# A change to a kernel

A Trainium2 kernel in raw Bass. Each change is traced through the code before it is run; then its result is given, and at the end why.

## The inputs

From the reference program:

~~~python
D_MODEL = 1024
BATCH = 1
SEQ = 256
DEPTH = 1
GRID_W = 64
MEM_LEN = 256
MEM_HEADS = 4
MEM_HEAD_DIM = 128
HEAD_DIM = 64
NA_HEADS = 8
NA_WIN_ROWS = 8
NA_WIN_COLS = 16
DIL_GROUPS = ((128, 1), (512, 4), (2048, 16))
DIL_HEADS_PER_GROUP = 4
DIL_HEADS = DIL_HEADS_PER_GROUP * len(DIL_GROUPS)
DIL_BLOCK = 128
T5_BUCKETS = 32
T5_MAX_DIST = 1024
N_EXPERTS = 32
TOP_K = 4
D_FF = D_MODEL
SWIGLU_ALPHA = 1.702
SWIGLU_LIMIT = 7.0
MOE_BLOCK = 128
RMS_EPS = 1e-6
NEG_INF = -1e30
N_BRANCH = 3
WIDTH_A = NA_HEADS * HEAD_DIM
WIDTH_B = DIL_HEADS * HEAD_DIM
WIDTH_B_OUT = DIL_HEADS_PER_GROUP * HEAD_DIM
WIDTH_C = MEM_HEADS * MEM_HEAD_DIM
IN_COLS = 3 * WIDTH_A + 3 * WIDTH_B + WIDTH_C + N_BRANCH * D_MODEL
kernel_name = "hybrid_gated_na_dilated_mem_moe_encoder"
_drawn_inputs = setup_inputs
def setup_inputs(seed: int = 0) -> dict:
    key = jax.random.key(seed)
    ks = jax.random.split(key, 24)
    f32 = jnp.float32
    nrm = lambda k, shape, s: jax.random.normal(k, shape, f32) * s
    L = DEPTH
    return {
        "x": nrm(ks[0], (BATCH, SEQ, D_MODEL), 1.0),
        "mem": nrm(ks[1], (BATCH, MEM_LEN, D_MODEL), 1.0),
        "attn_norm_g": 1.0 + nrm(ks[2], (L, D_MODEL), 0.02),
        "mem_norm_g": 1.0 + nrm(ks[3], (L, D_MODEL), 0.02),
        "w_in": nrm(ks[4], (L, D_MODEL, IN_COLS), D_MODEL ** -0.5),
        "w_mem_kv": nrm(ks[5], (L, D_MODEL, 2 * WIDTH_C), D_MODEL ** -0.5),
        "na_rpb": nrm(ks[6], (L, NA_HEADS, 2 * NA_WIN_ROWS - 1, 2 * NA_WIN_COLS - 1), 0.2),
        "t5_rel_bias": nrm(ks[7], (T5_BUCKETS, DIL_HEADS), 0.2),
        "w_branch_a": nrm(ks[8], (L, WIDTH_A, D_MODEL), WIDTH_A ** -0.5),
        "w_branch_b": nrm(ks[9], (L, WIDTH_B_OUT, D_MODEL), WIDTH_B_OUT ** -0.5),
        "w_branch_c": nrm(ks[10], (L, WIDTH_C, D_MODEL), WIDTH_C ** -0.5),
        "w_out": nrm(ks[11], (L, D_MODEL, D_MODEL), D_MODEL ** -0.5),
        "ffn_norm_g": 1.0 + nrm(ks[12], (L, D_MODEL), 0.02),
        "router_w": nrm(ks[13], (L, D_MODEL, N_EXPERTS), D_MODEL ** -0.5),
        "router_b": nrm(ks[14], (L, N_EXPERTS), 0.01),
        "expert_w_gate_up": nrm(ks[15], (L, N_EXPERTS, D_MODEL, 2 * D_FF), D_MODEL ** -0.5),
        "expert_b_gate_up": nrm(ks[16], (L, N_EXPERTS, 2 * D_FF), 0.02),
        "expert_w_down": nrm(ks[17], (L, N_EXPERTS, D_FF, D_MODEL), D_FF ** -0.5),
        "expert_b_down": nrm(ks[18], (L, N_EXPERTS, D_MODEL), 0.02),
        "final_norm_g": 1.0 + nrm(ks[19], (D_MODEL,), 0.02),
    }
def setup_inputs(seed=0):
    import zlib
    import numpy as np
    out = dict(_drawn_inputs(seed))
    spreads = {}
    factors = {'mem_norm_g': 5.021,
     'expert_b_gate_up': 5.124,
     'expert_b_down': 5.932,
     'final_norm_g': 8.055,
     'na_rpb': 2.867,
     't5_rel_bias': 6.426,
     'router_b': 3.416}
    for name, (base, spread) in spreads.items():
        noise = np.random.default_rng([zlib.crc32(name.encode()), seed]).standard_normal(out[name].shape)
        drawn = base * np.exp(spread * noise) if base else spread * noise
        out[name] = __import__('jax').numpy.asarray(drawn.astype(out[name].dtype))
    for name, factor in factors.items():
        out[name] = (out[name] * factor).astype(out[name].dtype)
    return out
~~~

## The kernel

This version passes the check below. Parts that the changes do not touch are left out, as marked.

~~~python
import math
from contextlib import ExitStack
import numpy as np
# ... lines 4 to 9 stand in the diff
AX_X = mybir.AxisListType.X
P = 128
D = 1024
KC = D // P
S = 256
T = S // P
MEM = 256
GRID_W, WIN_COLS, WIN_ROWS = 64, 16, 8
NA_HEADS, HD = 8, 64
DIL = (1, 4, 16)
DIL_WINDOW = (128, 512, 2048)
GROUP_HEADS = 4
DIL_HEADS = GROUP_HEADS * len(DIL)
MEM_HEADS, MEM_HD = 4, 128
T5_BUCKETS, T5_MAX_DIST = 32, 1024
EXPERTS, TOP_K = 32, 4
ALPHA, LIMIT, EPS = 1.702, 7.0, 1e-6
NEG = -1e30
SENTINEL = -3e38
REPLACED = -3.2e38
NO_SLOT = 4096.0
# ... lines 31 to 38 stand in the diff
IMG = 3 * P
SLOTS_W = 256
FRONT = ([("mem", i) for i in range(4)] + [("in", i) for i in (15, 16)] + [("in", i) for i in range(15)]
         + [("in", i) for i in range(17, 21)] + [("branch_a", 0), ("branch_a", 1)]
         + [("in", i) for i in range(25, 29)] + [("branch_c", 0), ("branch_c", 1)]
         + [("in", i) for i in range(21, 25)] + [("branch_b", 0)] + [("out", i) for i in range(4)])
NF = len(FRONT)
# ... lines 46 to 55 stand in the diff
           15: MEM_HD ** -0.5, 16: MEM_HD ** -0.5}
GATE_BRANCH = {**{i: (0, i - 17) for i in range(17, 21)}, **{i: (1, i - 25) for i in range(25, 29)},
               **{i: (0, i - 21) for i in range(21, 25)}}
def image_rows(u):
    kind, j, g = UNITS[u]
    return 2 * j if kind == "A" else NA_HEADS + g * GROUP_HEADS + 2 * j
def unit_blocks(u):
    kind, j, g = UNITS[u]
    if kind == "A":
# ... lines 65 to 70 stand in the diff
    w_in = t["w_in"].rearrange("l (k p) c -> (l p) k c", p=P)
    w_mem = t["w_mem_kv"].rearrange("l (k p) c -> (l p) k c", p=P)
    w_out = t["w_out"].rearrange("l (k p) c -> (l p) k c", p=P)
    w_br = {b: t[f"w_{b}"].rearrange("l (k p) c -> (l p) k c", p=P) for b in ("branch_a", "branch_b", "branch_c")}
# ... lines 75 to 77 left out
    na_rows = t["na_rows"]
    t5_scratch = nc.dram_tensor("t5_scratch", [DIL_HEADS, REL], F32, kind="Internal").ap()
    with ExitStack() as ctx:
        def sb(name, shape, dt=F32):
# ... lines 82 to 90 stand in the diff
        na_mask = sb("na_mask", [P, GRID_W])
        g_rows = sb("g_rows", [3 * KC, P])
        g_cols = sb("g_cols", [P, 4 * KC])
# ... lines 94 to 115 stand in the diff
            if len(dims) == 3:
                return flat.rearrange("p (a b c) -> p a b c", a=dims[0], b=dims[1])
# ... lines 118 to 136 stand in the diff
            place[0] += int(np.prod(dims))
            return area(at, *dims)
        brow = moe(2 * D)
        b_dn = moe(D)[0:EXPERTS, :]
        final_g = moe(D)
        iota = moe(D)
# ... lines 143 to 147 left out
        aT = moe(4, P)
# ... lines 149 to 152 left out
        keys = moe(T, EXPERTS + 4)
        okeys = moe(T, EXPERTS)
        count, extra, ends = moe(EXPERTS), moe(EXPERTS), moe(EXPERTS)
        tmp_a, tmp_b = moe(T, EXPERTS), moe(T, EXPERTS)
        ends_le = moe(MAX_OVERFLOW, EXPERTS)
# ... lines 158 to 164 stand in the diff
        ps = ctx.enter_context(nc.psum_tensor("ps", [P, 8, 512], F32))
        landed = [sem(f"landed{i}") for i in range(RING)]
        first_in, t5_in_done, consts_in = sem("first_in"), sem("t5_in_done"), sem("consts_in")
# ... lines 168 to 174 stand in the diff
        chunk_used = sem("chunk_used")
        gcols_ps, gcols_ok = sem("gcols_ps"), sem("gcols_ok")
        t5_ps, t5_copied = sem("t5_ps"), sem("t5_copied")
# ... lines 178 to 186 stand in the diff
        front_evac = sem("front_evac")
        scores_ready, scores_drained = sem("scores_ready"), sem("scores_drained")
        max_ready, exp_done, probs_ready = sem("max_ready"), sem("exp_done"), sem("probs_ready")
        probs_turned, pT_dve, pT_act = sem("probs_turned"), sem("pT_dve"), sem("pT_act")
        pv_done, out_evac = sem("pv_done"), sem("out_evac")
        merged_ready = sem("merged_ready")
        x1_ready = sem("x1_ready")
        router_ps, top_ready = sem("router_ps"), sem("top_ready")
        mask_ready, rank_ps, wsel_ready = sem("mask_ready"), sem("rank_ps"), sem("wsel_ready")
        wT_ps, wT_ok = sem("wT_ps"), sem("wT_ok")
        routed = sem("routed")
        P_ready, gathered, XT_ready = sem("P_ready"), sem("gathered"), sem("XT_ready")
        PW_ready, WT_ps, WT_ready = sem("PW_ready"), sem("WT_ps"), sem("WT_ready")
        gate_ready, gu_drained, sig_ready = sem("gate_ready"), sem("gu_drained"), sem("sig_ready")
        prod_ready, act_ready = sem("prod_ready"), sem("act_ready")
        aT_ps, aT_ready, y_ready, scattered = sem("aT_ps"), sem("aT_ready"), sem("y_ready"), sem("scattered")
        final_ready = sem("final_ready")
        dve_chain = sem("dve_chain")
        eps_ready = sem("eps_ready")
        block = ctx.enter_context(nc.Block())
# ... lines 207 to 213 stand in the diff
            dims = [list(d) for d in ap.ap]
            return bass.AP(ap.tensor, ap.offset, dims[:axis] + [[0, n]] + dims[axis:])
        def reversed_tiles(ap):
            dims = [list(d) for d in ap.ap]
            step, n = dims[-1]
            return bass.AP(ap.tensor, ap.offset + (P - 1) * step, dims[:-1] + [[P * step, n // P], [-step, P]])
        @block.sync
        def _(sp):
            sp.dma_start(mem_raw, t["mem"].rearrange("b (t p) d -> (b p) t d", p=P)).then_inc(mem_in, 16)
            sp.dma_start(ident[:], t["ident"]).then_inc(first_in, 16)
            sp.dma_start(g_rows[:], t["g_rows"]).then_inc(first_in, 16)
            for i in range(NF):
                if i == 1:
                    sp.dma_start(x[:], t["x"].rearrange("b (t p) d -> (b p) t d", p=P)).then_inc(x_in, 16)
                    sp.dma_start(t5_in[0:T5_BUCKETS, :], t["t5_rel_bias"]).then_inc(t5_in_done, 16)
                    sp.dma_start(t5_in[T5_BUCKETS:T5_BUCKETS + 3, :], t["group_of_head"]).then_inc(t5_in_done, 16)
                    sp.dma_start(onehot[:], t["bucket_onehot"]).then_inc(t5_in_done, 16)
                if i >= FRONT_RING:
                    sp.wait_ge(chunk_used, i - FRONT_RING + 1)
                kind, n = FRONT[i]
                dst = ring[:, i % FRONT_RING, :]
                if kind in ("mem", "in", "out"):
                    src = {"mem": w_mem, "in": w_in, "out": w_out}[kind][:, :, n * SLOTS_W:(n + 1) * SLOTS_W]
                    dst = dst.rearrange("p (k c) -> p k c", k=KC)
                elif kind == "branch_b":
                    src, dst = w_br[kind], dst.rearrange("p (k c) -> p k c", k=2)
# ... lines 240 to 250 stand in the diff
                        src = w_gu[bass.ds(e, 1), :, j, :].rearrange("o p c -> (o p) c")
                        dst = ring[:, r, :]
                    else:
                        src = w_dn[bass.ds(e, 1), :, 2 * (j - KC):2 * (j - KC) + 2, :].rearrange("o p k c -> (o p) k c")
                        dst = ring[:, r, :].rearrange("p (k c) -> p k c", k=2)
                    sp.dma_start(dst, src).then_inc(landed[r], 16)
            def first_lap(n):
                def wait_for(j):
                    c = EXPERT_CHUNKS * n + j
# ... lines 260 to 276 stand in the diff
                        sp.wait_ge(chunk_used, it * (4 * EXPERT_CHUNKS) + (NF + EXPERT_CHUNKS * q + j - RING + 1))
                    load_expert(it * 4 + q, it * 4 + q, EXPERT_CHUNKS * q, q % 2, wait_for)
            sp.wait_ge(routed, 1)
            n_over = sp.value_load(ovf[0:1, MAX_OVERFLOW:MAX_OVERFLOW + 1], min_val=0, max_val=MAX_OVERFLOW)
            with sp.If(0 < n_over):
                with sp.Fori(0, MAX_OVERFLOW) as b:
                    with sp.If(b < n_over):
                        e_b = sp.value_load(ovf[0:1, bass.ds(b, 1)], min_val=0, max_val=EXPERTS - 1)
                        def wait_for(j):
                            sp.wait_ge(chunk_used, b * EXPERT_CHUNKS + (NF + EXPERT_CHUNKS * (EXPERTS - 1) + j + 1))
                        load_expert(e_b, b + EXPERTS, 0, 0, wait_for)
            sp.wait_ge(final_ready, 1)
            sp.dma_start(t["out"].rearrange("b (t p) d -> (b p) t d", p=P), final).then_inc(out_saved, 16)
            sp.wait_ge(out_saved, 16)
        @block.gpsimd
# ... lines 292 to 317 stand in the diff
            last.then_inc(normed, 1)
        @block.tensor
        def _(pe):
            def mm(out, lhsT, rhs, start, stop, **kw):
                return nc.tensor.matmul(out, lhsT, rhs, start=start, stop=stop, **kw)
            def turn(src, m, first_bank):
                pe.wait_ge(normed, m + 1)
                for k in range(KC):
# ... lines 326 to 328 left out
                    if k % 2:
                        last.then_inc(turned, 1)
            pe.wait_ge(first_in, 32)
            nc.tensor.transpose(ps[:, 6, 0:3 * KC], g_rows[:], ident[0:3 * KC, 0:3 * KC]).then_inc(gcols_ps, 1)
            turn(mem_n, 0, 0)
            def head_scores(u):
                kind, j, g = UNITS[u]
                pe.wait_ge(front_evac, {"C": 6, "A": 12, "B": 21}[kind])
# ... lines 337 to 344 stand in the diff
                        if kind == "C":
                            h = 2 * j + hh
                            last = mm(out, qkT[:, 20 + h, tt * P:(tt + 1) * P], mkT[:, h, :], True, True)
                        else:
                            qb, kb, _ = unit_blocks(u)
                            rows = slice(64 * hh, 64 * hh + 64)
                            last = mm(out, qkT[rows, qb, tt * P:(tt + 1) * P], qkT[rows, kb, :], True, True)
                last.then_inc(scores_ready, 1)
            def turn_probs(u):
                pe.wait_ge(probs_ready, u + 1)
                if u == 0:
                    pe.wait_ge(t5_copied, 1)
# ... lines 357 to 365 left out
            def attend(u):
# ... lines 367 to 372 left out
                for kt in range(T):
                    for hh in range(2):
# ... lines 375 to 377 left out
                        _, _, vc = unit_blocks(u)
# ... lines 379 to 386 left out
                last.then_inc(pv_done, 1)
            def turn_x1(s):
                pe.wait_ge(front_evac, OUT0 + s + 1)
                for k in range(2):
                    for tt in range(T):
                        last = nc.tensor.transpose(ps[:, 2 + s, k * S + tt * P:k * S + (tt + 1) * P],
                                                   x[:, tt, (2 * s + k) * P:(2 * s + k + 1) * P], ident[:])
                last.then_inc(x1_turned, 1)
            def router_part(s):
                pe.wait_ge(x1T_dve if s % 2 else x1T_act, s // 2 + 1)
# ... lines 397 to 412 stand in the diff
                chunk = ring[:, i % FRONT_RING, :]
                prev_y = i and FRONT[i - 1][0].startswith("branch")
# ... lines 415 to 442 stand in the diff
                    first = {"branch_a": 0, "branch_c": 20, "branch_b": 8}[kind]
                    halves, kc = (2, 2) if kind == "branch_b" else (1, 4)
                    chunk = chunk.rearrange("p (k h c) -> p k h c", k=kc, h=halves)
                    for half in range(halves):
                        for tt in range(T):
# ... lines 448 to 454 stand in the diff
                    s = STEP_AFTER[i]
                    if s < NU:
                        head_scores(s)
                    if 0 <= s - TURN_LAG < NU:
# ... lines 459 to 461 left out
                if kind == "branch_b":
                    for half in range(2):
                        pe.wait_ge(merged_ready, half + 1)
                        for k in range(4 * half, 4 * half + 4):
# ... lines 466 to 468 left out
                            if k % 2:
                                last.then_inc(turned, 1)
            turn_x1(3)
            pe.wait_ge(consts_in, 80)
# ... lines 473 to 485 left out
            mm(ps[:, 7, 64:64 + EXPERTS], ones[:], mask[:, 1, :], False, True).then_inc(rank_ps, 1)
# ... lines 487 to 499 left out
            def expert(n, c, fills, wt_slot, bias_slot, bias_fill, xt, xt_fill, gather):
                def slot(j):
                    return ring_slot(c + j)
                def chunk_landed(j):
                    pe.wait_ge(landed[slot(j)], (fills + ((c + j) // RING + 1 + front_fills(slot(j)))) * 16)
                pe.wait_ge(brow_in[bias_slot], bias_fill)
# ... lines 506 to 510 left out
                for k in range(KC):
# ... lines 512 to 516 left out
                    last.then_inc(chunk_used, 1)
# ... lines 518 to 532 left out
                for j in range(KC, EXPERT_CHUNKS):
# ... lines 534 to 540 left out
                    last.then_inc(chunk_used, 1)
# ... lines 542 to 550 left out
            pe.wait_ge(late_in, 48)
# ... lines 552 to 587 left out
        def _(act):
            def square_sums(src, junk, m, before=None):
                for tt in range(T):
                    last = nc.scalar.activation(junk[:, tt, :], src[:, tt, :], ACT.Square, accum_out=sumsq[:, m, tt:tt + 1])
                last.then_inc(sq_done, 1)
# ... lines 593 to 615 stand in the diff
                act.wait_ge(max_ready, o + 1)
                for hh in range(2):
                    for tt in range(T):
                        p = scores[:, u % 4, hh, tt, :]
                        last = nc.scalar.activation(p, p, ACT.Exp, bias=neg_max[:, o, 2 * hh + tt:2 * hh + tt + 1],
# ... lines 621 to 628 stand in the diff
                        act.wait_ge(t5_saved, 16)
                    src = ps[:, i % 2, :].rearrange("p (t c) -> p t c", t=2)
                    if kind == "mem":
                        if n < 2:
                            e = nc.scalar.copy(mkT[:, 2 * n:2 * n + 2, :], src)
# ... lines 634 to 638 left out
                    elif n in QKT:
                        e = nc.scalar.mul(qkT[:, QKT[n]:QKT[n] + 2, :], src, Q_SCALE.get(n, 1.0))
                    elif n in V_COL:
                        e = nc.scalar.copy(v[:, :, V_COL[n]:V_COL[n] + 256], src)
                    else:
# ... lines 644 to 649 stand in the diff
                    if 0 <= u < NU:
                        act.wait_ge(probs_turned, u + 1)
                        if u >= 2:
                            act.wait_ge(pv_done, u - 1)
                        nc.scalar.copy(pT[:, u % 2, 1], ps[:, 7, :].rearrange("p (k q) -> p k q", k=2)).then_inc(pT_act, 1)
# ... lines 655 to 659 left out
                    if 0 <= u < NU and u == last_unit_of(OUTPUT_OF[u]):
                        kind_u, j, g = UNITS[u]
                        o = OUTPUT_OF[u]
                        act.wait_ge(pv_done, u + 1)
                        if kind_u == "C":
                            e = nc.scalar.copy(qkT[:, 20 + 2 * j:22 + 2 * j, :],
                                               ps[:, 4 + o % 2, :].rearrange("p (h q) -> p h q", h=2))
                        else:
# ... lines 668 to 674 stand in the diff
                    if c:
                        act.wait_ge(square_parts, c)
                    for tt in range(T):
                        last = nc.scalar.activation(sq_tmp[:, tt, :], x[:, tt, c * SLOTS_W:(c + 1) * SLOTS_W], ACT.Square,
# ... lines 679 to 689 left out
            nc.scalar.activation(rstd[:, 2, :], sumsq[:, 2, :], ACT.Sqrt, scale=1.0 / D, bias=eps[:, 0:1]).then_inc(std_ready, 1)
# ... lines 691 to 703 left out
            def expert(n, wt_slot, gathered_next):
                act.wait_ge(WT_ps, n + 2)
                nc.scalar.copy(WT[:, wt_slot, :], ps[:, 3, 0:S]).then_inc(WT_ready, 1)
# ... lines 707 to 709 left out
                act.wait_ge(chunk_used, NF + EXPERT_CHUNKS * (n + 1))
                nc.scalar.copy(y_sb, ps[:, 3, :]).then_inc(y_ready, 1)
# ... lines 712 to 725 left out
        def _(dve):
            vec = nc.vector
            links = [0]
            def link(i):
                links[0] += 1
                i.then_inc(dve_chain, 1)
                dve.wait_ge(dve_chain, links[0])
            def normalise(src, dst, m):
                dve.wait_ge(std_ready, m + 1)
                link(vec.reciprocal(rstd[:, m, :], rstd[:, m, :]))
# ... lines 736 to 751 stand in the diff
            vec.tensor_copy(g_cols[:, 0:3 * KC], ps[:, 6, 0:3 * KC]).then_inc(gcols_ok, 1)
# ... lines 753 to 760 stand in the diff
                if kind.startswith("branch"):
                    dve.wait_ge(chunk_used, i + 1)
                    dve.wait_ge(front_evac, i)
                    for half in range(2 if kind == "branch_b" else 1):
# ... lines 765 to 770 left out
                        else:
                            link(vec.tensor_tensor(g, g, y, ALU.mult))
                            last = vec.tensor_tensor(m, m, g, ALU.add)
                            if kind == "branch_b":
                                last.then_inc(merged_ready, 1)
                    if kind == "branch_b":
                        dve.wait_ge(merged_ready, 2)
                        last = vec.memset(b_tmp[:], 0.0)
                    last.then_inc(front_evac, 1)
                if kind == "out":
                    dve.wait_ge(chunk_used, i + 1)
# ... lines 782 to 784 left out
                    if n in (1, 3):
                        if n == 3:
                            dve.wait_ge(front_evac, NF)
# ... lines 788 to 796 left out
                if i in STEP_AFTER:
                    s = STEP_AFTER[i]
                    if s < NU:
                        kind_u, j, g = UNITS[s]
                        dve.wait_ge(scores_ready, s + 1)
# ... lines 802 to 810 stand in the diff
                            src = ps[:, 2:4, tt * S:(tt + 1) * S]
                            dst = scores[:, s % 4, :, tt, :]
                            if kind_u == "C":
                                last = vec.tensor_copy(dst, src)
                            else:
                                last = vec.tensor_tensor(dst, src, image[:, b, :, P - P * tt:P - P * tt + S], ALU.add)
                        last.then_inc(scores_drained, 1)
                        dve.wait_ge(scores_drained, s + 1)
# ... lines 819 to 821 left out
                        if s == last_unit_of(o):
# ... lines 823 to 825 left out
                            vec.tensor_scalar(neg_max[:, o, :], row_max[:, s, :], -1.0, None, ALU.mult).then_inc(max_ready, 1)
                    u = s - TURN_LAG
                    if 0 <= u < NU:
                        dve.wait_ge(probs_turned, u + 1)
                        if u >= 2:
                            dve.wait_ge(pv_done, u - 1)
                        vec.tensor_copy(pT[:, u % 2, 0], ps[:, 6, :].rearrange("p (k q) -> p k q", k=2)).then_inc(pT_dve, 1)
                    if s < NU and s == last_unit_of(OUTPUT_OF[s]):
# ... lines 834 to 840 left out
                        link(vec.reciprocal(inv_sum[:, o, :], total))
                        for w in range(NU):
                            if OUTPUT_OF[w] == o:
# ... lines 844 to 850 stand in the diff
            dve.wait_ge(std_ready, 3)
            vec.reciprocal(rstd[:, 2, :], rstd[:, 2, :]).then_inc(rstd_ready, 1)
            dve.wait_ge(parts_ps, 1)
            vec.tensor_copy(router_parts, ps[:, 6, 0:S]).then_inc(parts_in, 1)
# ... lines 855 to 861 left out
            vec.tensor_scalar(neg_top, top8[:, :, 0], -1.0, None, ALU.mult).then_inc(top_ready, 1)
# ... lines 863 to 871 left out
            vec.tensor_tensor(w_sel, prob_m, bcast(w_inv, 2, EXPERTS), ALU.mult).then_inc(wsel_ready, 1)
# ... lines 873 to 885 left out
            dve.wait_ge(late_in, 48)
            gather_matrix(0, BLK, iota[:, 0:BLK])
            keys_at[1] = slice(1, 2)
            gather_matrix(BLK, BLK, iota[:, 0:BLK]).then_inc(P_ready, 1)
            dve.wait_ge(wT_ps, 1)
            vec.tensor_copy(wT_sel, ps[0:EXPERTS, 1, 0:S]).then_inc(wT_ok, 1)
# ... lines 892 to 906 left out
            vec.tensor_copy(ovf[:, MAX_OVERFLOW:], ends[:, EXPERTS - 1:EXPERTS]).then_inc(routed, 1)
            def expert(n, key_tile, slots, e):
# ... lines 909 to 913 left out
                dve.wait_ge(chunk_used, NF + EXPERT_CHUNKS * n + KC)
# ... lines 915 to 918 left out
                vec.scalar_tensor_tensor(up_c, up_c, 1.0, gate_c, ALU.add, ALU.mult).then_inc(prod_ready, 1)
                dve.wait_ge(prod_ready, n + 1)
                dve.wait_ge(sig_ready, n + 1)
                vec.tensor_tensor(sig, up_c, sig, ALU.mult).then_inc(act_ready, 1)
                dve.wait_ge(aT_ps, n + 1)
                vec.tensor_copy(aT, ps[:, 2, :].rearrange("p (f s) -> p f s", f=4)).then_inc(aT_ready, 1)
# ... lines 925 to 936 left out
            with dve.If(0 < n_over):
                with dve.Fori(0, MAX_OVERFLOW) as b:
                    with dve.If(b < n_over):
# ... lines 940 to 943 left out
                        gather_matrix(0, BLK, slots).then_inc(P_ready, 1)
# ... lines 945 to 965 left out
def constants():
    rel = np.arange(REL) - (S - 1)
    onehot = np.zeros((T5_BUCKETS + 3, REL), np.float32)
    onehot[t5_bucket(rel), np.arange(REL)] = 1.0
# ... lines 970 to 984 left out
def kernel(**inputs):
# ... lines 986 to 992 left out
    rows = np.zeros((NA_HEADS, REL), rpb.dtype)
# ... lines 994 to 1004 left out
~~~

## The check

Each version is built for the chip and then run in the instruction-level simulator with its race detector on. The run must end, and the outputs must be finite and agree with the reference within bounds. A version can fail by a data race, a semaphore race, a deadlock, NaN or inf, wrong values, a read of memory that it has not written, or a refusal by the build. The simulator fills memory that was never written with NaN and refuses most reads of bytes that still belong to an earlier tile. The race detector takes semaphore waits and drains, with what follows from them, as order. Queue order serves between TensorE's matmuls and transposes, except in the row-tile case below; on another engine it does not order a compute instruction's write after an earlier compute instruction's read, whatever the distance. It also counts as data races, when nothing orders them, two engines on one PSUM bank and 32-partition quadrant, reads included; two matmuls from different row tiles of one tiling mode into one bank and quadrant; and two Pool instructions in which different Q7 cores both read or both write the same 16 partitions, the cores being counted from each operand's start partition. A wait on an engine's compute instruction covers its earlier compute instructions. Most reads of SBUF or PSUM bytes last written under another tensor's name are refused, padding included.

## Change 1, to the kernel above

~~~diff
--- before.py
+++ after.py
@@ -4,6 +4,7 @@
 import concourse.bass as bass
 from concourse import mybir
 F32 = mybir.dt.float32
+F32R = mybir.dt.float32r
 I32 = mybir.dt.int32
 ALU = mybir.AluOpType
 ACT = mybir.ActivationFunctionType
@@ -31,8 +32,12 @@
 BLK = 64
 CHUNK = 2048
 RING = 16
-FRONT_RING = 10
-SCORE_SLOTS = 2
+FRONT_RING = 6
+SPLIT_SLOT = 6
+SCORE_SLOT = 10
+FRONT_SLOT = 12
+FRONT_WORK = 19200
+IMAGES = 3
 EXPERT_CHUNKS = 12
 MAX_OVERFLOW = S * TOP_K // BLK
 REL = 2 * S
@@ -46,10 +51,14 @@
 OUT0 = NF - 4
 UNITS = [("C", 0, 0), ("C", 1, 0)] + [("A", j, 0) for j in range(4)] + [("B", j, g) for j in range(2) for g in range(3)]
 NU = len(UNITS)
+SPLITS = [i for i, (kind, _) in enumerate(FRONT) if kind in ("mem", "in", "out")]
 OUTPUT_OF = [0, 1, 2, 3, 4, 5, 6, 6, 6, 7, 7, 7]
 TURN_LAG, PV_LAG = 3, 4
 STEP_AFTER = {6: 0, 7: 1, 11: 2, 12: 3, 13: 4, 14: 5, 20: 6, 21: 7, 22: 8, 23: 9, 24: 10, 27: 11, 28: 12, 29: 13,
               30: 14, 31: 15}
+T5_STORE_AFTER = 11
+STEP_SLOT = {s: i for i, s in STEP_AFTER.items()}
+IMAGE_AFTER = {u: 9 if u < 2 + IMAGES else STEP_SLOT[u - IMAGES] + FRONT_RING for u in range(2, NU)}
 QKT = {0: 0, 1: 2, 2: 4, 3: 6, 6: 8, 7: 10, 8: 12, 9: 14, 10: 16, 11: 18, 15: 20, 16: 22}
 V_COL = {4: 0, 5: 256, 12: 512, 13: 768, 14: 1024}
 Q_SCALE = {0: HD ** -0.5, 1: HD ** -0.5, 6: HD ** -0.5, 7: HD ** -0.5, 8: HD ** -0.5,
@@ -65,6 +74,8 @@
         return j, 4 + j, 128 * j
     b = g * 2 + j
     return 8 + b, 14 + b, 512 + 128 * b
+def split_parts(h, w):
+    return ((h[0], w[0]), (h[1], w[0]), (h[0], w[1]))
 def last_unit_of(o):
     return max(u for u in range(NU) if OUTPUT_OF[u] == o)
 def build(nc, t):
@@ -82,9 +93,6 @@
             return ctx.enter_context(nc.sbuf_tensor(name, shape, dt))
         def sem(name):
             return ctx.enter_context(nc.semaphore(name))
-        FRONT0, MOE0 = (FRONT_RING + SCORE_SLOTS) * CHUNK, RING * CHUNK
-        arena = sb("arena", [P, FRONT0 + 20480])
-        ring = arena[:, 0:RING * CHUNK].rearrange("p (r c) -> p r c", r=RING)
         ident = sb("ident", [P, P])
         earlier = sb("earlier", [P, P])
         ones = sb("ones", [P, P])
@@ -94,22 +102,27 @@
         eps = sb("eps", [P, 1])
         x = sb("x_tokens", [P, T, D])
         xn = sb("x_normed", [P, T, D])
-        hT = sb("h_T", [P, KC, S])
+        hHL = sb("h_T_parts", [P, 2, KC, S], F32R)
+        h_at = nc.sbuf_base - 2 * KC * S * 4
         rw = sb("router_w_sb", [P, KC, EXPERTS])
         rb = sb("router_b_sb", [P, EXPERTS])
         stack4 = sb("stack4", [P, EXPERTS])
         sumsq = sb("sumsq", [P, 4, T])
         rstd = sb("rstd", [P, 4, T])
-        onehot = sb("onehot", [T5_BUCKETS + 3, REL])
-        t5_in = sb("t5_in", [T5_BUCKETS + 3, DIL_HEADS])
         row_max = sb("row_max", [P, NU, 4])
         neg_max = sb("neg_max", [P, 8, 4])
         exp_sum = sb("exp_sum", [P, NU, 4])
         inv_sum = sb("inv_sum", [P, 8, 4])
         b_tmp = sb("b_tmp", [P, 2, 4])
+        base = -(-nc.sbuf_base // 64) * 64
+        FRONT0, MOE0 = FRONT_SLOT * CHUNK, RING * CHUNK
+        arena = nc.alloc_sbuf_tensor_at("arena", [P, FRONT0 + FRONT_WORK], F32, offset=base)
+        ring = arena[:, 0:RING * CHUNK].rearrange("p (r c) -> p r c", r=RING)
+        def split_at(name, at, *dims):
+            return nc.alloc_sbuf_tensor_at(name, [P, *dims], F32R, offset=base + 4 * at)
         def area(off, *dims):
             n = int(np.prod(dims))
-            assert off + n <= FRONT0 + 20480
+            assert off + n <= FRONT0 + FRONT_WORK
             flat = arena[:, off:off + n]
             if len(dims) == 2:
                 return flat.rearrange("p (a b) -> p a b", a=dims[0])
@@ -118,19 +131,23 @@
             if len(dims) == 4:
                 return flat.rearrange("p (a b c d) -> p a b c d", a=dims[0], b=dims[1], c=dims[2])
             return flat
-        image = area(FRONT0, 4, 2, IMG)
-        pT = area(FRONT0 + 3072, 2, 2, 2, S)
-        qkT = area(FRONT0 + 5120, 24, S)
-        v = area(FRONT0 + 11264, T, 1280)
-        mkT = area(FRONT0 + 13824, MEM_HEADS, MEM)
-        mv = area(FRONT0 + 14848, T, MEM_HEADS * MEM_HD)
-        gates = area(FRONT0 + 15872, 2, T, D)
-        mem_raw = area(FRONT0 + 3072, T, D)
-        mem_n = area(FRONT0 + 15872, T, D)
-        t5_rows = area(FRONT0 + 15872, REL)[0:DIL_HEADS, :]
-        mT = area(FRONT0 + 15872 + 2048, KC, MEM)
-        scores = ring[:, FRONT_RING:FRONT_RING + SCORE_SLOTS, :].rearrange("p a (b h t k) -> p (a b) h t k", b=2, h=2, t=2)
-        XT = hT[:].rearrange("p k s -> p (k s)").rearrange("p (b k s) -> p b k s", b=2, k=KC)
+        image = area(FRONT0, IMAGES, 2, IMG)
+        pT = area(FRONT0 + 2304, 2, 2, 2, S)
+        qkT = area(FRONT0 + 4352, 24, S)
+        v = area(FRONT0 + 10496, T, 1280)
+        mkT = area(FRONT0 + 13056, MEM_HEADS, MEM)
+        mv = area(FRONT0 + 14080, T, MEM_HEADS * MEM_HD)
+        gates = area(FRONT0 + 15104, 2, T, D)
+        onehot = area(FRONT0 + 10496, REL)[0:T5_BUCKETS + 3, :]
+        t5_in = area(FRONT0 + 11008, DIL_HEADS)[0:T5_BUCKETS + 3, :]
+        mem_raw = area(FRONT0 + 2304, T, D)
+        mem_n = area(FRONT0 + 15104, T, D)
+        t5_rows = area(FRONT0 + 15104, REL)[0:DIL_HEADS, :]
+        hT = area(FRONT0 + 15104 + 2048, KC, S)
+        scores = ring[:, SCORE_SLOT:FRONT_SLOT, :].rearrange("p a (b h t k) -> p (a b) h t k", b=2, h=2, t=2)
+        wHL = split_at("w_parts", SPLIT_SLOT * CHUNK, 2, 2, CHUNK)
+        mHL = split_at("mem_T_parts", FRONT0 + 4352, 2, KC, MEM)
+        XT = nc.alloc_sbuf_tensor_at("gathered_T", [P, 2, KC, 2 * BLK], F32, offset=h_at)
         place = [MOE0]
         def moe(*dims):
             at = place[0]
@@ -158,7 +175,7 @@
         ovf_f = moe(MAX_OVERFLOW)
         wT_sel = moe(S)[0:EXPERTS, :]
         router_parts = moe(S)
-        sq_tmp = moe(T, SLOTS_W)
+        sq_tmp = aT.rearrange("p f s -> p (f s)").rearrange("p (t c) -> p t c", t=T)
         part_sums = moe(T, 4)
         final = xn[:]
         ovf = sb("ovf", [P, MAX_OVERFLOW + 1], I32)
@@ -168,7 +185,7 @@
         mem_in = sem("mem_in")
         x_in = sem("x_in")
         t5_saved = sem("t5_saved")
-        image_in = [sem(f"image_in{i}") for i in range(4)]
+        image_in = [sem(f"image_in{i}") for i in range(IMAGES)]
         late_in = sem("late_in")
         brow_in = [sem(f"brow_in{i}") for i in range(2)]
         out_saved = sem("out_saved")
@@ -178,9 +195,11 @@
         rstd_ready, x1T_act, x1T_dve, parts_ps, parts_in, square_parts = (
             sem("rstd_ready"), sem("x1T_act"), sem("x1T_dve"), sem("parts_ps"), sem("parts_in"), sem("square_parts"))
         x1_turned = sem("x1_turned")
+        high_ready, low_ready = sem("high_ready"), sem("low_ready")
+        act_chain = sem("act_chain")
         normed = sem("normed")
         turned = sem("turned")
-        hT_act, hT_dve = sem("hT_act"), sem("hT_dve")
+        hT_act, h_split = sem("hT_act"), sem("h_split")
         sums_ready = sem("sums_ready")
         sq_done, std_ready = sem("sq_done"), sem("std_ready")
         probs_exp = sem("probs_exp")
@@ -207,7 +226,7 @@
         def front_landed(eng, i):
             eng.wait_ge(landed[i % FRONT_RING], 16 * (i // FRONT_RING + 1))
         def ring_slot(c):
-            return (c + NF % FRONT_RING) % RING
+            return (c + SCORE_SLOT) % RING
         def front_fills(r):
             return len(range(r, NF, FRONT_RING)) if r < FRONT_RING else 0
         def bcast(ap, axis, n):
@@ -240,11 +259,24 @@
                 else:
                     src, dst = w_br[kind][:, :, n * 512:(n + 1) * 512], dst.rearrange("p (k c) -> p k c", k=4)
                 sp.dma_start(dst, src).then_inc(landed[i % FRONT_RING], 16)
-            def load_expert(e, n, c, bias_slot, wait_for, bias_before=0):
+                if i == T5_STORE_AFTER:
+                    sp.wait_ge(t5_copied, 1)
+                    sp.dma_start(t5_scratch, t5_rows).then_inc(t5_saved, 16)
+                    sp.wait_ge(t5_saved, 16)
+                for u in range(2, NU):
+                    if i != IMAGE_AFTER[u]:
+                        continue
+                    if u - 2 >= IMAGES:
+                        sp.wait_ge(scores_drained, u - IMAGES + 1)
+                    row = image_rows(u)
+                    rows, row = (na_rows, row) if row < NA_HEADS else (t5_scratch, row - NA_HEADS)
+                    sp.dma_start(image[:, (u - 2) % IMAGES], bass.AP(rows.tensor, row * REL, [[1, P], [REL, 2], [1, IMG]])
+                                 ).then_inc(image_in[(u - 2) % IMAGES], 16)
+            def load_expert(e, n, c, bias_slot, wait_for):
                 for j in range(EXPERT_CHUNKS):
                     r = ring_slot(c + j)
                     wait_for(j)
-                    if j == bias_before:
+                    if j == 0:
                         sp.dma_start(brow[64 * bias_slot:64 * bias_slot + 1, :], b_gu[0, bass.ds(e, 1), :]
                                      ).then_inc(brow_in[bias_slot], 16)
                     if j < KC:
@@ -260,17 +292,21 @@
                     r = ring_slot(c)
                     if j == 0 and n >= 2:
                         sp.wait_ge(chunk_used, NF + EXPERT_CHUNKS * (n - 2) + 1)
-                    if c == FRONT_RING - 2:
-                        sp.wait_ge(pv_done, NU)
-                        sp.wait_ge(merged_ready, 2)
-                        sp.wait_ge(chunk_used, OUT0)
                     if c >= RING:
                         sp.wait_ge(chunk_used, NF + c - RING + 1)
                     elif r < FRONT_RING:
                         sp.wait_ge(chunk_used, max(i for i in range(NF) if i % FRONT_RING == r) + 1)
+                    elif r < SCORE_SLOT:
+                        sp.wait_ge(chunk_used, NF)
                 return wait_for
+            sp.wait_ge(pv_done, NU)
+            sp.wait_ge(merged_ready, 2)
+            sp.wait_ge(chunk_used, OUT0)
+            sp.dma_start(b_dn, t["expert_b_down"].rearrange("l e c -> (l e) c")).then_inc(late_in, 16)
+            sp.dma_start(final_g, bass.AP(t["final_norm_g"].tensor, 0, [[0, P], [1, D]])).then_inc(late_in, 16)
+            sp.dma_start(iota, bass.AP(t["iota"].tensor, 0, [[0, P], [1, D]])).then_inc(late_in, 16)
             for e in range(4):
-                load_expert(e, e, EXPERT_CHUNKS * e, e % 2, first_lap(e), 0 if e else FRONT_RING - 2)
+                load_expert(e, e, EXPERT_CHUNKS * e, e % 2, first_lap(e))
             with sp.Fori(1, EXPERTS // 4) as it:
                 for q in range(4):
                     def wait_for(j):
@@ -292,26 +328,15 @@
         def _(pool):
             pool.wait_ge(mem_in, 16)
             pool.dma_start(na_mask[:], t["na_mask"]).then_inc(consts_in, 16)
-            pool.wait_ge(t5_copied, 1)
-            pool.dma_start(t5_scratch, t5_rows).then_inc(t5_saved, 16)
-            pool.wait_ge(t5_saved, 16)
-            for u in range(2, NU):
-                i = u - 2
-                if i >= 4:
-                    pool.wait_ge(scores_drained, u - 3)
-                row = image_rows(u)
-                rows, row = (na_rows, row) if row < NA_HEADS else (t5_scratch, row - NA_HEADS)
-                pool.dma_start(image[:, i % 4], bass.AP(rows.tensor, row * REL, [[1, P], [REL, 2], [1, IMG]])
-                               ).then_inc(image_in[i % 4], 16)
             pool.dma_start(earlier[:], t["earlier"]).then_inc(consts_in, 16)
             pool.dma_start(stack4[:], t["stack4"]).then_inc(consts_in, 16)
             pool.dma_start(rw[:], t["router_w"].rearrange("l (k p) e -> (l p) k e", p=P)).then_inc(consts_in, 16)
             pool.dma_start(rb[:], bass.AP(t["router_b"].tensor, 0, [[0, P], [1, EXPERTS]])).then_inc(consts_in, 16)
-            pool.wait_ge(merged_ready, 2)
-            pool.wait_ge(chunk_used, OUT0)
-            pool.dma_start(b_dn, t["expert_b_down"].rearrange("l e c -> (l e) c")).then_inc(late_in, 16)
-            pool.dma_start(final_g, bass.AP(t["final_norm_g"].tensor, 0, [[0, P], [1, D]])).then_inc(late_in, 16)
-            pool.dma_start(iota, bass.AP(t["iota"].tensor, 0, [[0, P], [1, D]])).then_inc(late_in, 16)
+            for m, i in enumerate(SPLITS):
+                front_landed(pool, i)
+                pool.wait_ge(high_ready, m + 1)
+                nc.gpsimd.tensor_tensor(wHL[:, m % 2, 1, :], ring[:, i % FRONT_RING, :], wHL[:, m % 2, 0, :].bitcast(F32),
+                                        ALU.subtract).then_inc(low_ready, 1)
             pool.wait_ge(rstd_ready, 1)
             for tt in range(T):
                 last = nc.gpsimd.tensor_scalar(xn[:, tt, :], x[:, tt, :], rstd[:, 2, tt:tt + 1], None, ALU.mult)
@@ -337,8 +362,7 @@
                 if u:
                     pe.wait_ge(scores_drained, u)
                 else:
-                    pe.wait_ge(hT_act, 8)
-                    pe.wait_ge(hT_dve, 8)
+                    pe.wait_ge(h_split, 8)
                 for tt in range(T):
                     for hh in range(2):
                         out = ps[:, 2 + hh, tt * S:(tt + 1) * S]
@@ -397,16 +421,24 @@
                 for k in range(2):
                     last = mm(ps[32 * s:32 * s + EXPERTS, 6, 0:S], rw[:, 2 * s + k, :], x1T[:, 2 * s + k, :], k == 0, k == 1)
                 return last
+            def products(i, w, h, weights_out):
+                for b in range(2):
+                    for k in range(KC):
+                        for a, (ha, wa) in enumerate(split_parts((0, 1), (0, 1))):
+                            if weights_out:
+                                lhsT, rhs = w[:, wa, k, b * P:(b + 1) * P], h[:, ha, k, :]
+                            else:
+                                lhsT, rhs = h[:, ha, k, b * P:(b + 1) * P], w[:, wa, k, :]
+                            last = mm(ps[:, i % 2, b * S:(b + 1) * S], lhsT, rhs, k == 0 and a == 0, k == KC - 1 and a == 2)
+                last.then_inc(chunk_used, 1)
             for i, (kind, n) in enumerate(FRONT):
                 if i == 0:
-                    pe.wait_ge(hT_act, 4)
-                    pe.wait_ge(hT_dve, 4)
-                if i == 2:
+                    pe.wait_ge(h_split, 4)
+                if i == 1:
                     pe.wait_ge(gcols_ok, 1)
                     turn(xn, 1, 4)
                 if i == 4:
-                    pe.wait_ge(hT_act, 8)
-                    pe.wait_ge(hT_dve, 8)
+                    pe.wait_ge(h_split, 8)
                     pe.wait_ge(t5_in_done, 48)
                     mm(ps[0:DIL_HEADS, 7, :], t5_in[:], onehot[:], True, True).then_inc(t5_ps, 1)
                 front_landed(pe, i)
@@ -415,28 +447,17 @@
                 if kind in ("mem", "in"):
                     if i >= 2:
                         pe.wait_ge(front_evac, i if prev_y else i - 1)
-                    chunk = chunk.rearrange("p (k c) -> p k c", k=KC)
-                    src = mT if kind == "mem" else hT
-                    if (kind == "mem" and n < 2) or (kind == "in" and n in QKT):
-                        for b in range(2):
-                            for k in range(KC):
-                                last = mm(ps[:, i % 2, b * S:(b + 1) * S], chunk[:, k, b * P:(b + 1) * P], src[:, k, :],
-                                          k == 0, k == KC - 1)
-                    else:
-                        for tt in range(T):
-                            for k in range(KC):
-                                last = mm(ps[:, i % 2, tt * S:(tt + 1) * S], src[:, k, tt * P:(tt + 1) * P], chunk[:, k, :],
-                                          k == 0, k == KC - 1)
+                    m = SPLITS.index(i)
+                    pe.wait_ge(low_ready, m + 1)
+                    products(i, wHL[:, m % 2].rearrange("p a (k c) -> p a k c", k=KC), mHL if kind == "mem" else hHL,
+                             (kind == "mem" and n < 2) or (kind == "in" and n in QKT))
                 elif kind == "out":
                     if i == OUT0:
-                        pe.wait_ge(hT_act, 12)
-                        pe.wait_ge(hT_dve, 12)
+                        pe.wait_ge(h_split, 12)
                     pe.wait_ge(front_evac, i if prev_y else i - 1)
-                    chunk = chunk.rearrange("p (k c) -> p k c", k=KC)
-                    for tt in range(T):
-                        for k in range(KC):
-                            last = mm(ps[:, i % 2, tt * S:(tt + 1) * S], hT[:, k, tt * P:(tt + 1) * P], chunk[:, k, :],
-                                      k == 0, k == KC - 1)
+                    m = SPLITS.index(i)
+                    pe.wait_ge(low_ready, m + 1)
+                    products(i, wHL[:, m % 2].rearrange("p a (k c) -> p a k c", k=KC), hHL, False)
                 else:
                     pe.wait_ge(front_evac, i)
                     pe.wait_ge(out_evac, {"branch_a": 6, "branch_c": 2, "branch_b": 8}[kind])
@@ -448,7 +469,8 @@
                             for k in range(kc):
                                 last = mm(ps[:, 2 * half + tt, :], qkT[:, first + k, tt * P:(tt + 1) * P],
                                           chunk[:, k, half, :], k == 0, k == kc - 1)
-                last.then_inc(chunk_used, 1)
+                if kind.startswith("branch"):
+                    last.then_inc(chunk_used, 1)
                 if i > OUT0:
                     turn_x1(i - OUT0 - 1)
                 if i in STEP_AFTER:
@@ -593,23 +615,37 @@
                 act.wait_ge(sq_done, (m if before is None else before - 1) + 1)
                 nc.scalar.activation(rstd[:, m, :], sumsq[:, m, :], ACT.Sqrt, scale=1.0 / D, bias=eps[:, 0:1]
                                      ).then_inc(std_ready, 1)
-            def hT_evac(dst, turn_no, gain):
-                for k in (2, 3, 6, 7):
+            links = [0]
+            def hT_evac(parts, turn_no, gain):
+                for k in (2, 6):
                     act.wait_ge(turned, 4 * turn_no + k // 2 + 1)
-                    bank = {0: 0, 1: 4, 2: 4, 3: 2}[turn_no] + k // 2
-                    src = ps[:, bank, (k % 2) * S:(k % 2 + 1) * S]
-                    if gain is None:
-                        i = nc.scalar.copy(dst[:, k, :], src)
-                    else:
-                        i = nc.scalar.mul(dst[:, k, :], src, g_cols[:, gain * KC + k:gain * KC + k + 1])
-                    i.then_inc(hT_act, 1)
+                    if turn_no and k == 2:
+                        act.wait_ge(h_split, 4 * turn_no)
+                    for kk in (k, k + 1):
+                        src = ps[:, {0: 0, 1: 4, 2: 4}[turn_no] + k // 2, (kk % 2) * S:(kk % 2 + 1) * S]
+                        if gain is None:
+                            last = nc.scalar.copy(hT[:, kk, :], src)
+                        else:
+                            last = nc.scalar.mul(hT[:, kk, :], src, g_cols[:, gain * KC + kk:gain * KC + kk + 1])
+                    last.then_inc(act_chain, 1)
+                    links[0] += 1
+                    act.wait_ge(act_chain, links[0])
+                    nc.scalar.copy(parts[:, 0, k:k + 2, :], hT[:, k:k + 2, :]).then_inc(hT_act, 1)
+            def high_part(m):
+                i = SPLITS[m]
+                front_landed(act, i)
+                if m >= 2:
+                    act.wait_ge(chunk_used, SPLITS[m - 2] + 1)
+                nc.scalar.copy(wHL[:, m % 2, 0, :], ring[:, i % FRONT_RING, :]).then_inc(high_ready, 1)
             act.wait_ge(eps_ready, 1)
             act.wait_ge(mem_in, 16)
             square_sums(mem_raw, mem_n, 0)
+            high_part(0)
             act.wait_ge(x_in, 16)
             square_sums(x, xn, 1)
             act.wait_ge(gcols_ok, 1)
-            hT_evac(mT, 0, 0)
+            hT_evac(mHL, 0, 0)
+            high_part(1)
             def exps(u):
                 kind, j, g = UNITS[u]
                 o = OUTPUT_OF[u]
@@ -621,8 +657,10 @@
                                                     accum_out=exp_sum[:, u, 2 * hh + tt:2 * hh + tt + 1])
                 last.then_inc(exp_done, 1)
             for i, (kind, n) in enumerate(FRONT):
-                if i == 2:
-                    hT_evac(hT, 1, 1)
+                if i == 1:
+                    hT_evac(hHL, 1, 1)
+                if i in SPLITS and SPLITS.index(i) + 2 < len(SPLITS):
+                    high_part(SPLITS.index(i) + 2)
                 if kind in ("mem", "in"):
                     act.wait_ge(chunk_used, i + 1)
                     if kind == "in" and n in GATE_BRANCH:
@@ -644,6 +682,8 @@
                         buf, c = GATE_BRANCH[n]
                         e = nc.scalar.activation(gates[:, buf, :, c * 256:(c + 1) * 256], src, ACT.Sigmoid)
                     e.then_inc(front_evac, 1)
+                if kind == "branch_b":
+                    hT_evac(hHL, 2, None)
                 if i in STEP_AFTER:
                     s = STEP_AFTER[i]
                     u = s - TURN_LAG
@@ -668,7 +708,6 @@
                             e = nc.scalar.copy(qkT[:, j + (8 if kind_u == "B" else 0), :].rearrange("p (t q) -> p t q", t=T),
                                                reversed_tiles(ps[:, 4 + o % 2, 0:S]))
                         e.then_inc(out_evac, 1)
-            hT_evac(hT, 2, None)
             for c in range(4):
                 if c < 3:
                     act.wait_ge(front_evac, OUT0 + c + 1)
@@ -736,16 +775,23 @@
                 for tt in range(T):
                     last = vec.tensor_scalar(dst[:, tt, :], src[:, tt, :], rstd[:, m, tt:tt + 1], None, ALU.mult)
                 last.then_inc(normed, 1)
-            def hT_evac(dst, turn_no, gain):
-                for k in (0, 1, 4, 5):
-                    dve.wait_ge(turned, 4 * turn_no + k // 2 + 1)
-                    bank = {0: 0, 1: 4, 2: 4, 3: 2}[turn_no] + k // 2
-                    src = ps[:, bank, (k % 2) * S:(k % 2 + 1) * S]
-                    if gain is None:
-                        i = vec.tensor_copy(dst[:, k, :], src)
+            def hT_evac(parts, turn_no, gain):
+                for k in (0, 2, 4, 6):
+                    if k % 4 == 0:
+                        dve.wait_ge(turned, 4 * turn_no + k // 2 + 1)
+                        for kk in (k, k + 1):
+                            src = ps[:, {0: 0, 1: 4, 2: 4}[turn_no] + k // 2, (kk % 2) * S:(kk % 2 + 1) * S]
+                            if gain is None:
+                                last = vec.tensor_copy(hT[:, kk, :], src)
+                            else:
+                                last = vec.tensor_scalar(hT[:, kk, :], src, g_cols[:, gain * KC + kk:gain * KC + kk + 1], None,
+                                                         ALU.mult)
+                        link(last)
+                        link(vec.tensor_copy(parts[:, 0, k:k + 2, :], hT[:, k:k + 2, :]))
                     else:
-                        i = vec.tensor_scalar(dst[:, k, :], src, g_cols[:, gain * KC + k:gain * KC + k + 1], None, ALU.mult)
-                    i.then_inc(hT_dve, 1)
+                        dve.wait_ge(hT_act, 2 * turn_no + (k + 2) // 4)
+                    vec.tensor_tensor(parts[:, 1, k:k + 2, :], hT[:, k:k + 2, :], parts[:, 0, k:k + 2, :].bitcast(F32),
+                                      ALU.subtract).then_inc(h_split, 1)
             vec.memset(eps[:], EPS).then_inc(eps_ready, 1)
             link(vec.memset(ones[:], 1.0))
             dve.wait_ge(gcols_ps, 1)
@@ -753,8 +799,8 @@
             normalise(mem_raw, mem_n, 0)
             normalise(x, xn, 1)
             dve.wait_ge(gcols_ok, 1)
-            hT_evac(mT, 0, 0)
-            hT_evac(hT, 1, 1)
+            hT_evac(mHL, 0, 0)
+            hT_evac(hHL, 1, 1)
             dve.wait_ge(t5_ps, 1)
             vec.tensor_copy(t5_rows, ps[0:DIL_HEADS, 7, :]).then_inc(t5_copied, 1)
             for i, (kind, n) in enumerate(FRONT):
@@ -802,9 +848,10 @@
                         if s >= 4:
                             dve.wait_ge(probs_turned, s - 3)
                         if kind_u != "C":
-                            b = (s - 2) % 4
-                            dve.wait_ge(image_in[b], 16 * ((s - 2) // 4 + 1))
+                            b = (s - 2) % IMAGES
+                            dve.wait_ge(image_in[b], 16 * ((s - 2) // IMAGES + 1))
                             if kind_u == "A":
+                                dve.wait_ge(consts_in, 80)
                                 im = image[:, b].rearrange("p h (r c) -> p (h r) c", c=GRID_W)
                                 link(vec.tensor_tensor(im, im, bcast(na_mask[:], 1, 2 * IMG // GRID_W), ALU.add))
                         for tt in range(T):
@@ -844,7 +891,7 @@
                                 p = scores[:, w % 4].rearrange("p h t k -> p (h t) k")
                                 vec.tensor_tensor(p, p, bcast(inv_sum[:, o, :], 2, S), ALU.mult).then_inc(probs_ready, 1)
                 if kind == "branch_b":
-                    hT_evac(hT, 2, None)
+                    hT_evac(hHL, 2, None)
             link(vec.memset(logits[:, :, EXPERTS:], SENTINEL))
             link(vec.memset(keys[:, :, EXPERTS:], -NO_SLOT))
             vec.memset(b_tmp[:], 0.0).then_inc(gu_drained, 1)
~~~

### Trace

1. Hunks in order.
 - Constants: F32R, `FRONT_RING` 10 to 6, `SPLIT_SLOT`, `SCORE_SLOT`, `FRONT_SLOT`, `FRONT_WORK`, `IMAGES`, `SPLITS`, `IMAGE_AFTER`, `split_parts`.
 - SBUF: arena moved last through `alloc_sbuf_tensor_at`; `hHL` replaces `hT`; `onehot` and `t5_in` enter the arena; areas are re-offset; `wHL`, `mHL`, `XT` are separately named overlays; `sq_tmp` shares `aT`.
 - Semaphores: three `image_in`, `high_ready`, `low_ready`, `act_chain`, `h_split`; `hT_dve` goes; `ring_slot` changes.
 - SP: takes the t5 store, images, late constants and new first-lap waits.
 - Pool: loses those and computes `wHL[..1..]`.
 - PE: `products` with three matmuls per k; turn 1 at i == 1.
 - ACT: `high_part`, new `hT_evac`, turn 2 moved into the loop.
 - DVE: new `hT_evac`, image slots modulo 3, a `consts_in` wait.

2. Layout. Ring slots 0-5 hold front chunks, 6-9 hold `wHL` (2·2·2048 = 8192 words, four slots), 10-11 hold scores, and FRONT0 is slot 12. Work area: image 0-2304, pT to 4352, qkT to 10496, v to 13056, mkT to 14080, mv to 15104, gates to 19200, equal to `FRONT_WORK`. No two of these overlap.

3. Space, in bytes per partition with 32-byte padding. Three 128-square tensors 1536, na_mask 256, g_rows 512, g_cols 128, eps 32, x and xn 16384, hHL 16384, rw 1024, rb and stack4 256, sumsq and rstd 64, statistics 672: 37248, a multiple of 64. Arena is 43776·4 = 175104, giving 212352; `ovf` adds 96, giving 212448. The usable space the Trainium skill gives is about 208 KiB, so it fits with about 400 to spare. The moe total includes lines left out and cannot be formed; `area` asserts it.

4. `ovf = sb("ovf", ...)` is allocated after the arena. Does it land on the arena's first bytes? That depends on whether `alloc_sbuf_tensor_at` advances `nc.sbuf_base`, which is not printed. This stays a risk, not a finding.

5. Overlay names. `wHL` is written by ACT (part 0) and Pool (part 1) and read as `wHL`. `mHL` is written in turn 0 and read by PE only for kind "mem". Its bytes (4352-8448) become qkT under the arena's name at i = 4, after ACT waits `chunk_used` 5. `XT` is written and read as `gathered_T` over `hHL`; `h_at` subtracts 2·8·256·4 = 16384, exactly hHL's size. Its writers are left out, but they follow routing, hence the out matmuls.

6. Is the split pipeline ordered? For m = 0: ACT `front_landed`, copy, `high_ready` 1; Pool waits 1, subtracts, `low_ready` 1; PE waits 1. For m = 2, ACT waits `chunk_used` 1, so PE has read slot 0 of `wHL`, and Pool before it. SP refills ring slot 0 for chunk 6 at `chunk_used` 1, which implies both ACT and Pool have finished with chunk 0. Last m = 36 (chunk 41) waits `SPLITS[34]+1` = 40. Closed by `pe.wait_ge(low_ready, m + 1)`. Pool's operands are all SBUF from partition 0, so its cores keep to their own partitions.

7. `hT_evac`. ACT increments `hT_act` twice a turn; DVE waits 2·turn + 1 at k = 2 and + 2 at k = 6, correct. `h_split` reaches 4, 8, 12, matching PE's waits. Does DVE in turn 1 overwrite `hT[0:2]` unordered after its turn-0 read? `turned` 5 comes from PE after PE waited `h_split` 4, so it is ordered. ACT has its own `h_split` 4·turn wait. For turn 2, `turned` 9 follows PE's wait on 8.

8. `hT` shares gates buffer 1 (17152-19200). Gates there are first written at i = 27 after `chunk_used` 28, behind PE's `h_split` 8. In turn 2 the last gate reads precede `merged_ready`, which precedes `turned`. Later moe writes follow chunk 38, behind `h_split` 12.

9. `onehot` and `t5_in` lie in v (10496-11020). PE reads them at i = 4; v is first written for chunk 10. `t5_rows` replaces `mem_n` after PE's turn 0, and gates buffer 0 waits `t5_saved`. `mem_raw` ends at 4352, where `mHL` starts.

10. PSUM. Turn 0 uses banks 0-3: DVE has 0 and 2, ACT 1 and 3. PE's chunk 0 into bank 0 waits `h_split` 4, which includes ACT's part. Turn 1 uses 4-7; bank 6's `g_cols` read is closed by `gcols_ok`. The t5 matmul into bank 7 follows `h_split` 8. In `products`, each half finishes its group before the other's start flag clears the bank, so no partial sum is lost.

11. Deadlock through SP's images. `IMAGE_AFTER`: units 2-4 at 9; 5-8 at 17, 18, 19, 20; 9-11 at 26, 27, 28. After 17, SP waits `scores_drained` 3, unit 2 at slot 11; chunk 17 itself needed `chunk_used` 12. Unit 5 is consumed at slot 14, but DVE waiting there does not stop PE or ACT before chunk 17 is issued. After 26, SP waits 7, unit 6 at slot 20; after 28, 9, unit 8 at slot 22. Each needs only images issued earlier.

12. ACT now waits ahead for landings. At i = 16 it wants chunk 18, behind image 5 (unit 2). At i = 23 it wants 27, behind image 9 (unit 6, slot 20). At i = 24 it wants 28, behind unit 7 at slot 21. At i = 27 it wants 29, behind unit 8. ACT has already done the exponentials those units depend on. At i = 10 it wants 12, behind `t5_copied`, which PE feeds at i = 4. At i = 36 it wants 39, needing `chunk_used` 34. No cycle.

13. Image data. Slot reuse waits `u - IMAGES + 1`, and DVE waits `16 * ((s - 2) // IMAGES + 1)`: units 2, 5, 8, 11 share slot 0 with 16, 32, 48, 64. The mask is covered by `consts_in` 80, from five Pool DMAs.

14. Expert laps. `ring_slot`: c 0-1 gives 10-11, 2-5 gives 12-15, 6-11 gives 0-5, 12-15 gives 6-9. The first two groups follow `pv_done` NU, `merged_ready` 2 and `chunk_used` 38, so scores, images, pT and qkT are dead. Slots 0-5 wait their last chunk, and 6-9 wait `chunk_used` NF. Each front slot has 42/6 = 7 fills, as `front_fills` counts. Four experts make 48 chunks, three laps, so the modular offset holds. `late_in` still totals 48, over regions dead by then.

15. `sq_tmp` on `aT`: 512 words each. ACT's squares precede `std_ready`, long before DVE's first `aT` copy behind `aT_ps`.

16. Values: high·high, low·high and high·low keep nearly fp32 accuracy; the bitcast reads the rounded high part, and operands of each matmul are both F32R.

17. Forecast: no printed line gives a fault. The riskiest new access is ACT's write of `wHL[:, m % 2, 0, :]` over operands of an earlier product, closed by `act.wait_ge(chunk_used, SPLITS[m - 2] + 1)`. Remaining doubt lies in `ovf` after the fixed-address arena and the unprinted moe total. A pass is expected.

Verdict before the run: it passes the check (chance of passing: 69 in 100).

### Result

The version failed with a data race.

~~~text
RaceCondition: Single-core race (core 0)
WRITE(ovf) without proper synchronization with prior op WRITE(arena_49) that updates landed0 to 128, but this WRITE only waited on landed0 >= 112. The prior op is SDMA packets on HWDGE queue of SP (qSPDynamicHW) engines 0,1,2,3,4,5,6,7,8,9,10,11,12,13,14,15 (#70 on engine 0).
Prior Instruction I-175 :  SP DMACopy wait:S[chunk_used]>=37 out=[dt.float32@arena_49_set:[[43776, 128], [1, 2048]]] in=[dt.float32@in_expert_w_gate_up_set+1572864:[[2048, 128], [1, 2048]]] queue=qSPDynamicHW mode=Copy oob_is_err=True cce_op=AluOpType.bypass single_packet=False ant_dge_precooked=True  update:S[landed0]+=16
Current Instruction I-4809 : DVE TensorCopy wait:S[dve_chain]>=83 out=[dt.int32@ovf_set:[[17, 128], [1, 16]]] in=[dt.float32@arena_49_set+42782:[[43776, 128], [1, 16]]]  update:S[dve_chain]++1
~~~

## Trying a fix

Step 4: `ovf`, allocated after the arena, lands on ring slot 0. DVE's I-4809 waited `landed0` 112, the seven front fills; SP's I-175, expert chunk 6, makes 128. A wait would still leave weights corrupted. The repair must give `ovf` its own bytes, before `base` is read.

~~~diff
--- before.py
+++ after.py
@@ -115,4 +115,5 @@
         inv_sum = sb("inv_sum", [P, 8, 4])
         b_tmp = sb("b_tmp", [P, 2, 4])
+        ovf = sb("ovf", [P, MAX_OVERFLOW + 1], I32)
         base = -(-nc.sbuf_base // 64) * 64
         FRONT0, MOE0 = FRONT_SLOT * CHUNK, RING * CHUNK
@@ -179,5 +180,4 @@
         part_sums = moe(T, 4)
         final = xn[:]
-        ovf = sb("ovf", [P, MAX_OVERFLOW + 1], I32)
         ps = ctx.enter_context(nc.psum_tensor("ps", [P, 8, 512], F32))
         landed = [sem(f"landed{i}") for i in range(RING)]
~~~

`base` now follows `ovf`: 37248 + 96 = 37344, rounded up to 37376; with the arena's 175104 the end is 212480, under about 208 KiB. `h_at` is taken earlier and does not move, and no semaphore count changes. The remaining risks are another allocation after the arena in a left-out line, and a fault in the expert phase that the first race hid. A pass is more likely than not. Chance of passing: 77 in 100.

The patched version passed the check.

The run bears out that `ovf` needed bytes of its own: the race is gone, and no further fault showed in the simulator; the patched version was not run on a chip. The patch cures the fault. It adds no wait and gives up no overlap and no part of the change, only 32 more bytes of space than the count in step 3, because `base` is rounded up to 37376.

## Why change 1 failed

An explicit placement by `alloc_sbuf_tensor_at` takes the address that it is given. The overlap that the run reported implies that it does not reserve those bytes from the ordinary allocator, so a later `sb` tensor can start inside the placed one. Before the change `arena` was itself an `sb` tensor, and the allocator kept `ovf` apart from it.

A chip would be harmed too: expert weights and the overflow list overwrite each other, and the Trainium skill's architecture page calls unsynchronised access to the same memory a real hazard.

The trace in hindsight. Step 4 asked exactly the right question, "Does it land on the arena's first bytes?", and then left it as "a risk, not a finding". Step 3 had already assumed the answer by adding `ovf` after the arena's 175104 bytes.

The printed code argued against that assumption. `split_at` puts `wHL` and `mHL` inside the arena, and `XT` goes at `h_at`, over `hHL`, so explicit placement is used as an overlay, not as a reservation. `base` and `h_at` both read `nc.sbuf_base` as the ordinary allocator's end, and after those calls one more printed `sb` remained. Following the suspicion to the slots of step 14 would have given this race. Step 17's "no printed line gives a fault" was therefore false: the late `ovf` line is printed.

Step 5 also errs: chunk 4 writes `qkT` blocks 20 and 21, from word 9472 of the work area, beyond `mHL`, which ends at 8448. The `qkT` overlay of `mHL` begins with chunk 6 (`QKT` entry 0). The conclusion about order survives.

To carry over. When a tensor moves to a fixed-address placement taken from the allocator's current end, look for every ordinary allocation made after it, and treat each as overlapping until the code shows that the placement reserves its bytes.
